# A change to a kernel

A Trainium2 kernel in raw Bass. Each change is traced through the code before it is run; then its result is given, and at the end why.

## The inputs

From the reference program:

~~~python
D_MODEL = 1024
BATCH = 1
SEQ = 512
DEPTH = 1
GRID_W = 64
CTX_LEN = 256
HEAD_DIM = 64
NA_HEADS = 8
NA_WIDTH = NA_HEADS * HEAD_DIM
NA_WIN_H = 8
NA_WIN_W = 16
HY_WIDTH = D_MODEL // 2
HY_ORDER = 2
HY_SHORT = 3
HY_EMB = 33
HY_BANDS = (HY_EMB - 1) // 2
HY_FFN = 64
HY_FAST_DECAY = 0.3
HY_SLOW_DECAY = 1.5
HY_TARGET = 1e-2
HY_FILTER_SCALE = 0.008
HY_PROJ = (HY_ORDER + 1) * HY_WIDTH
FFN_HIDDEN = -(-(8 * D_MODEL) // (3 * 256)) * 256
N_MOD = 6
ROPE_THETA = 10000.0
RMS_EPS = 1e-6
NEG_INF = -1e30
IN_SPLITS = (NA_WIDTH, 2 * NA_WIDTH, 3 * NA_WIDTH, 3 * NA_WIDTH + HY_WIDTH,
             3 * NA_WIDTH + 2 * HY_WIDTH, 3 * NA_WIDTH + HY_PROJ, 3 * NA_WIDTH + HY_PROJ + D_MODEL)
IN_WIDTH = 3 * NA_WIDTH + HY_PROJ + 2 * D_MODEL
MEM_LEN = 256
EPS = 1e-6
MLA_HEADS = 8
Q_LORA = 384
KV_LORA = 256
D_NOPE = 64
D_ROPE = 32
D_QK = D_NOPE + D_ROPE
D_V = 64
MLA_WIDTH = MLA_HEADS * D_V
Q_BLOCK = 128
SSM_GROUPS = 32
SSM_GROUP_CH = 16
SSM_STATE = 64
DT_MIN = 1e-3
def setup_inputs(seed=0):
    out = dict(first_inputs(seed))
    for name, value in second_inputs(seed + 1).items():
        if name != "x":
            out[name + "_2"] = value
    return out
def setup_inputs(seed=0):
    import zlib
    import numpy as np
    out = dict(_drawn_inputs(seed))
    spreads = {}
    factors = {'norm1_g': 4.94,
     'norm2_g': 3.535,
     'na_rpb': 8.0,
     'norm_mix_g_2': 8.0,
     'q_a_norm_g_2': 8.0,
     'kv_a_norm_g_2': 8.0,
     'q_norm_g_2': 8.0,
     'k_norm_g_2': 8.0,
     'ssm_lambda_re_2': 64.0,
     'ssm_log_dt_2': 112.456,
     'ssm_b_re_2': 191.888,
     'ssm_b_im_2': 189.216,
     'ssm_c_re_2': 182.176,
     'ssm_c_im_2': 182.192,
     'b_glu_2': 64.0,
     'mem_norm_g_2': 8.0,
     'xq_norm_g_2': 8.0,
     'xk_norm_g_2': 8.0,
     'b_gate_2': 33.223,
     'norm_ffn_g_2': 3.737,
     'conv_b_2': 7.865,
     'ssm_lambda_im_2': 35.776}
    for name, (base, spread) in spreads.items():
        noise = np.random.default_rng([zlib.crc32(name.encode()), seed]).standard_normal(out[name].shape)
        drawn = base * np.exp(spread * noise) if base else spread * noise
        out[name] = __import__('jax').numpy.asarray(drawn.astype(out[name].dtype))
    for name, factor in factors.items():
        out[name] = (out[name] * factor).astype(out[name].dtype)
    return out
~~~

## The kernel

This version passes the check below. Parts that the changes do not touch are left out, as marked.

~~~python
import math
from contextlib import ExitStack
import numpy as np
import concourse.bass as bass
from concourse import mybir
F32 = mybir.dt.float32
F32R = mybir.dt.float32r
I32 = mybir.dt.int32
ALU = mybir.AluOpType
ACT = mybir.ActivationFunctionType
AX = mybir.AxisListType
P = 128
T = 512
TT = T // P
D = 1024
KD = D // P
CTX = 256
CT = CTX // P
HEADS = 8
# ... lines 20 to 31 left out
DQK, DNOPE, DROPE, DV = 96, 64, 32, 64
# ... lines 33 to 36 left out
RING = 4
# ... lines 38 to 61 left out
FIRST = {}
NS = 0
for _name, _n in STAGES:
    FIRST[_name] = NS
# ... lines 66 to 68 left out
X_AT, RAW_AT, RHIGH_AT, RLOW_AT, HHIGH_AT, HLOW_AT, W = 0, 8, 16, 24, 32, 40, 48
# ... lines 70 to 82 left out
def build(nc, a, out, STOP=99, dumps=None):
    ctx = ExitStack()
    with ctx:
        def at(name, tile, tiles, dtype=F32, width=512):
            return nc.alloc_sbuf_tensor_at(name, [P, tiles, width], dtype, offset=BASE + tile * TILE_BYTES)
# ... lines 88 to 94 left out
        bank = ctx.enter_context(nc.psum_tensor("bank", [P, 8, 512], F32))
# ... lines 96 to 165 left out
        mem_in = at("mem_in", W + 12, 8, width=CTX)
        hm_high = at("hm_high", W + 0, 8, F32R, CTX)
        hm_low = at("hm_low", W + 4, 8, F32R, CTX)
        kx = at("kx", W + 8, 4, width=CTX)
# ... lines 170 to 173 left out
        xq = at("xq", W + 18, 4)
        u_ssm = at("u_ssm", W + 22, 4)
        cmask = at("cmask", W + 26, 1)
        cq_high = at("cq_high", W + 28, 3, F32R)
# ... lines 178 to 184 stand in the diff
        k_head = [kh[:, i] for i in range(4)] + [kh2[:, i] for i in range(4)]
        v_mla = at("v_mla", W + 8, 4)
        rope2 = at("rope2", W + 32, 2)
        rope_w = at("rope_w", W + 34, 2)
        rope_a = at("rope_a", W + 27, 1)
        pos_i = at("pos_i", W + 27, 1, I32)
        att3 = dict(p=at("att3_p", W + 44, 2), pt=at("att3_pt", W + 46, 2))
# ... lines 192 to 213 left out
        slot_used = sem("slot_used")
# ... lines 215 to 223 left out
        norm_squared, norm_summed, norm_mean, norm_root, norm_scaled, norm_rounded, norm_done = (
            sem("norm_" + s) for s in ("squared", "summed", "mean", "root", "scaled", "rounded", "done"))
        att_scored, att_biased, att_exp, att_turned, att_copied, att_copied2, att_summed, att_scaled = (
            sem("att_" + s) for s in ("scored", "biased", "exp", "turned", "copied", "copied2", "summed", "scaled"))
        y_rounded, y_split = sem("y_rounded"), sem("y_split")
        in_copied = sem("in_copied")
        heads_squared, heads_summed, heads_log, heads_root, heads_done = (
            sem("heads_" + s) for s in ("squared", "summed", "log", "root", "done"))
# ... lines 232 to 235 left out
        def norm(name, tiles, width, size, gains, shifts=None, outs=None, split=None, scratch=W + 40, ready=None):
# ... lines 237 to 268 left out
        NORM = {}
# ... lines 270 to 272 left out
            squares += len(n["tiles"])
            outputs += len(n["tiles"])
            rounds += len(n["tiles"]) if n["split"] else 0
            n["done"] = outputs
            NORM[n["name"]] = n
        def norm_scalar(act, *names):
            def squares(n):
                w, r = n["width"], n["rows"]
                for k, t in enumerate(n["tiles"]):
                    i = n["squares"] + k
                    if n["ready"]:
                        act.wait_ge(n["ready"][0], n["ready"][1] + k + 1)
                    if i >= 2:
                        act.wait_ge(norm_summed, i - 1)
                    nc.scalar.activation(n["sq"][0:r, i % 2, 0:w], t, ACT.Square, scale=float(n["size"]) ** -0.5) \
                      .then_inc(norm_squared, 1)
            norms = [NORM[name] for name in names]
            squares(norms[0])
            for n, later in zip(norms, norms[1:] + [None]):
                if later:
                    squares(later)
                w, r = n["width"], n["rows"]
                act.wait_ge(norm_summed, n["squares"] + len(n["tiles"]))
                if n["index"] >= 2:
                    act.wait_ge(norm_done, NORMS[n["index"] - 2]["done"])
                nc.scalar.activation(n["root"][0:r, 0, 0:w], bank[0:r, n["bank"], 0:w], ACT.Ln, bias=v_("eps", 0, 1, 0, r)) \
                  .then_inc(norm_mean, 1)
                act.wait_ge(norm_mean, n["index"] + 1)
                nc.scalar.activation(n["root"][0:r, 0, 0:w], n["root"][0:r, 0, 0:w], ACT.Exp, scale=-0.5) \
                  .then_inc(norm_root, 1)
                if n["split"]:
                    for k in range(len(n["tiles"])):
                        act.wait_ge(norm_scaled, n["rounds"] + k + 1)
                        shift = n["shifts"][k] if n["shifts"] else v_("zero")
                        nc.scalar.activation(n["split"][0][k], n["t"][0:r, k % 2, 0:w], ACT.Identity,
                                             bias=shift).then_inc(norm_rounded, 1)
        def norm_tensor(pe, n):
            w, r = n["width"], n["rows"]
            if n["index"] >= 2:
                pe.wait_ge(norm_mean, n["index"] - 1)
            for k in range(len(n["tiles"])):
                i = n["squares"] + k
                pe.wait_ge(norm_squared, i + 1)
                nc.tensor.matmul(bank[0:r, n["bank"], 0:w], ones[0:r, 0:r], n["sq"][0:r, i % 2, 0:w],
                                 start=(k == 0), stop=(k == len(n["tiles"]) - 1)).then_inc(norm_summed, 1)
        def norm_vector(dve, link, n):
            w, r = n["width"], n["rows"]
            m = len(n["tiles"])
            dve.wait_ge(norm_root, n["index"] + 1)
            root = n["root"][0:r, 0, 0:w]
            if not n["split"]:
                for k in range(m):
                    nc.vector.scalar_tensor_tensor(out=n["outs"][k], in0=n["tiles"][k], scalar=n["gains"][k], in1=root,
                                                   op0=ALU.mult, op1=ALU.mult).then_inc(norm_done, 1)
                dve.wait_ge(norm_done, n["done"])
                return
            for k in range(m + 1):
                if k < m:
                    if k >= 2:
                        dve.wait_ge(norm_done, n["outputs"] + k - 1)
                    nc.vector.scalar_tensor_tensor(out=n["t"][0:r, k % 2, 0:w], in0=n["tiles"][k], scalar=n["gains"][k],
                                                   in1=root, op0=ALU.mult, op1=ALU.mult).then_inc(norm_scaled, 1)
                if k >= 1:
                    j = k - 1
                    dve.wait_ge(norm_rounded, n["rounds"] + j + 1)
                    shift = n["shifts"][j] if n["shifts"] else v_("zero")
                    nc.vector.scalar_tensor_tensor(out=n["split"][1][j], in0=n["t"][0:r, j % 2, 0:w], scalar=shift,
                                                   in1=n["split"][0][j], op0=ALU.add, op1=ALU.subtract).then_inc(norm_done, 1)
            dve.wait_ge(norm_done, n["done"])
        def group(tiles, width, rows, gain, scratch, ready):
            i = len(GROUPS)
# ... lines 344 to 353 stand in the diff
            def squares(g):
                act.wait_ge(in_copied, g["ready"])
                for k, t in enumerate(g["tiles"]):
                    i = 4 * g["index"] + k
                    if i >= 2:
                        act.wait_ge(heads_summed, i - 1)
                    nc.scalar.activation(g["sq"][0:g["rows"], i % 2, 0:g["width"]], t, ACT.Square,
                                         scale=float(g["rows"]) ** -0.5).then_inc(heads_squared, 1)
            squares(GROUPS[lo])
            for g in GROUPS[lo:hi]:
                if g["index"] + 1 < hi:
                    squares(GROUPS[g["index"] + 1])
                i, w, r = g["index"], g["width"], g["rows"]
                root = g["root"][0:r, :, 0:w]
                act.wait_ge(heads_summed, 4 * i + 4)
                if i:
                    act.wait_ge(heads_done, 4 * i)
                nc.scalar.activation(root, bank[0:r, g["bank"]:g["bank"] + 4, 0:w], ACT.Ln,
                                     bias=v_("eps", 0, 1, 0, r)).then_inc(heads_log, 1)
                act.wait_ge(heads_log, i + 1)
                nc.scalar.activation(root, root, ACT.Exp, scale=-0.5).then_inc(heads_root, 1)
        def heads_tensor(pe, lo, hi):
            for g in GROUPS[lo:hi]:
                if g["index"] >= 2:
                    pe.wait_ge(heads_log, g["index"] - 1)
                for k in range(4):
                    i, w, r = 4 * g["index"] + k, g["width"], g["rows"]
                    pe.wait_ge(heads_squared, i + 1)
                    nc.tensor.matmul(bank[0:r, g["bank"] + k, 0:w], ones[0:r, 0:r], g["sq"][0:r, i % 2, 0:w],
                                     start=True, stop=True).then_inc(heads_summed, 1)
        def heads_vector(dve, lo, hi):
            for g in GROUPS[lo:hi]:
                dve.wait_ge(heads_root, g["index"] + 1)
                for k, t in enumerate(g["tiles"]):
                    nc.vector.scalar_tensor_tensor(out=t, in0=t, scalar=g["gain"], in1=g["root"][0:g["rows"], k, 0:g["width"]],
                                                   op0=ALU.mult, op1=ALU.mult).then_inc(heads_done, 1)
        ATT = []
# ... lines 391 to 402 left out
        ATT1 = len(ATT)
# ... lines 404 to 410 left out
        ATT2 = len(ATT)
        for h in range(HEADS):
            for t in range(TT):
                w = (t + 1) * P
                ATT.append(dict(
                    at=att3, q=qh[0:DQK, h, t * P:t * P + P], k=k_head[h][0:DQK, 0:w], table=cmask[:, 0, T - w:T], width=w,
                    scale=float(DQK) ** -0.5, q2=None,
# ... lines 418 to 427 left out
        ATT_Y = {0: (0, 0), ATT1: (2, 8), ATT2: (0, 12)}
# ... lines 429 to 432 left out
        def att_tensor(pe, lo, hi):
            def scores(n):
                s = ATT[n]
                if n >= 2:
# ... lines 437 to 443 stand in the diff
                mm.then_inc(att_scored, 1)
            def turn(n):
                s = ATT[n]
                keys, near = len(s["values"]), s["near"]
                pe.wait_ge(att_scaled, n + 1)
                if n >= 1:
                    pe.wait_ge(att_copied, n)
                if s["seconds"] >= 1:
                    pe.wait_ge(att_copied2, s["seconds"])
                for i in range(keys):
                    b, c = (4, i) if i < near else (5, i - near)
                    mm = nc.tensor.transpose(bank[:, b, c * P:(c + 1) * P], s["at"]["p"][:, n % 2, i * P:(i + 1) * P], ident[:, :])
                mm.then_inc(att_turned, 1)
            def weigh(n):
                s = ATT[n]
                keys, near, tile, r = len(s["values"]), s["near"], s["tile"], s["rows"]
                pe.wait_ge(att_copied, n + 1)
                if keys > near:
                    pe.wait_ge(att_copied2, s["seconds_done"])
                if tile >= 2:
                    pe.wait_ge(y_split, ATT_Y[lo][1] + tile - 1)
                dv = s["values"][0].shape[1]
                for i in range(keys):
                    mm = nc.tensor.matmul(bank[r:r + dv, 6 + tile % 2, s["queries"]], s["values"][i],
                                          s["at"]["pt"][:, n % 2, i * P:(i + 1) * P], start=(i == 0), stop=(i == keys - 1))
                mm.then_inc(att_summed, 1)
            scores(lo)
            scores(lo + 1)
            for n in range(lo, hi + 1):
                if n + 2 < hi:
                    scores(n + 2)
                if n < hi:
                    turn(n)
                if n > lo:
                    weigh(n - 1)
        def att_scalar(act, lo, hi, between=None):
            branch, before = ATT_Y[lo]
            def exps(n):
                s = ATT[n]
                act.wait_ge(att_biased, n + 1)
                if n >= 2:
                    act.wait_ge(att_scaled, n - 1)
                j = n % 2
                neg = att_neg[:, j:j + 1]
                near = s["at"]["p"][:, j, 0:s["width"]]
                e = nc.scalar.activation(near, near, ACT.Exp, bias=neg, accum_out=att_sums[:, 2 * j:2 * j + 1])
                if s["q2"] is not None:
                    e = nc.scalar.activation(s["at"]["p"][:, j, T:T + CTX], bank[:, 2 + j, 0:CTX], ACT.Exp,
                                             bias=neg, accum_out=att_sums[:, 2 * j + 1:2 * j + 2])
                e.then_inc(att_exp, 1)
            def copied(n):
                s = ATT[n]
                keys, near = len(s["values"]), s["near"]
                if keys > near:
                    act.wait_ge(att_turned, n + 1)
                    if n >= 2:
                        act.wait_ge(att_summed, n - 1)
                    nc.scalar.activation(s["at"]["pt"][:, n % 2, near * P:keys * P], bank[:, 5, 0:(keys - near) * P],
                                         ACT.Copy).then_inc(att_copied2, 1)
            def rounded(n):
                c = last_of_tile(n, lo, hi)
                if c is not None:
                    act.wait_ge(att_summed, n + 1)
                    nc.scalar.activation(y_high[:, 4 * branch + c], bank[:, 6 + c % 2], ACT.Copy).then_inc(y_rounded, 1)
            exps(lo)
            for n in range(lo, hi):
                if n + 1 < hi:
                    exps(n + 1)
                if between:
                    between(n)
                if n > lo:
                    copied(n - 1)
                rounded(n - 2)
            copied(hi - 1)
            rounded(hi - 2)
            rounded(hi - 1)
        def att_vector(dve, link, lo, hi, between=None):
            branch, before = ATT_Y[lo]
# ... lines 522 to 534 left out
                link(nc.vector.tensor_tensor_reduce(s["at"]["p"][:, j, 0:w], bank[:, j, 0:w], s["table"], s["scale"], start,
                                                    ALU.add, ALU.max, att_max[:, 2 + j:3 + j]))
# ... lines 537 to 549 left out
            def copied(n):
# ... lines 551 to 555 left out
                nc.vector.tensor_copy(s["at"]["pt"][:, n % 2, 0:near * P], bank[:, 4, 0:near * P]).then_inc(att_copied, 1)
            def split(n):
                c = last_of_tile(n, lo, hi)
                if c is not None:
                    dve.wait_ge(y_rounded, before + c + 1)
                    nc.vector.tensor_tensor(y_low[:, 4 * branch + c], bank[:, 6 + c % 2], y_high[:, 4 * branch + c],
                                            ALU.subtract).then_inc(y_split, 1)
# ... lines 563 to 575 left out
            dve.wait_ge(y_split, before + 4)
        def product(o, w_high, w_low, a_high, a_low, start, stop):
            nc.tensor.matmul(o, w_high, a_high, start=start, stop=False)
            nc.tensor.matmul(o, w_high, a_low, start=False, stop=False)
# ... lines 580 to 587 stand in the diff
        def split_high(act, n, it=0):
            if isinstance(it, int) and n >= NS:
                return
            act.wait_ge(raw_loaded[n % RING], 16 * (n // RING + 1) + it * 16)
            if n >= RING:
                act.wait_ge(slot_used, it * 4 + (n - RING + 1))
            nc.scalar.activation(ring_high[:, n % RING], raw[:, n % RING], ACT.Copy).then_inc(high_ready, 1)
        H = [(h_high[:, k], h_low[:, k]) for k in range(8)]
        HC = [(hc_high[:, k], hc_low[:, k]) for k in range(8)]
        HM = [(hm_high[:, k], hm_low[:, k]) for k in range(8)]
# ... lines 598 to 609 left out
        up_gate, up_prod, up_rounded, up_low, up_centre, up_conv = (
            sem("up_" + s) for s in ("gate", "prod", "rounded", "low", "centre", "conv"))
        mem_loaded, mask_loaded, mla_roped, pos_loaded, rope_arg, rope_sin = (
            sem(s) for s in ("mem_loaded", "mask_loaded", "mla_roped", "pos_loaded", "rope_arg", "rope_sin"))
# ... lines 614 to 619 left out
        IN_MEM, IN_IN2, IN_QB, IN_K, IN_V = 6, 20, 28, 36, 40
# ... lines 621 to 623 left out
        def _(sp):
            def load(position, index):
                sp.dma_start(raw[:, position], a["stream"][bass.ds(index, 1)].rearrange("a p n -> (a p) n")) \
                  .then_inc(raw_loaded[position], 16)
# ... lines 628 to 639 left out
        def _(pool):
# ... lines 641 to 653 left out
            pool.wait_ge(y_split, 16)
            pool.wait_ge(s5_powers, 1)
            for s in range(ST):
# ... lines 657 to 666 left out
                first = link.mark(tt(t0, low_im, high_im, ALU.mult))
                link.mark(tt(e_im, low_re, high_im, ALU.mult))
                second = link.mark(tt(t1, low_im, high_re, ALU.mult))
                link.wait(first)
# ... lines 671 to 678 left out
        def _(act):
            copy = nc.scalar.activation
# ... lines 681 to 707 left out
            for j in range(4):
# ... lines 709 to 711 left out
                copy(k_plain[:, j], bank[:, j], ACT.Copy).then_inc(qkv_copied, 1)
                copy(kc[:, j], bank[:, 4 + j, 0:CTX], ACT.Copy).then_inc(qkv_copied, 1)
            for j in range(4):
                split_high(act, FIRST["v"] + j + 2)
            act.wait_ge(slot_used, FIRST["v"] + 4)
            for t in range(TT):
                copy(v_tok[:, t], bank[:, t], ACT.Copy).then_inc(qkv_copied, 1)
            for t in range(CT):
                copy(vc[:, t], bank[:, 4 + t], ACT.Copy).then_inc(qkv_copied, 1)
# ... lines 721 to 729 left out
            def next_loads(n):
                load_late(n + LATE_RING - 1)
                h = n // TT + 1
                if n % TT == 1 and 2 <= h < HEADS:
                    act.wait_ge(att_biased, TT * (h - 1))
                    act.dma_start(bias1[:, h % 2], a["bias"][h]).then_inc(bias_loaded[h % 2], 16)
            att_scalar(act, 0, ATT1, next_loads)
            act.wait_ge(y_split, 4)
# ... lines 738 to 740 left out
            for i in range(2):
                act.wait_ge(arg_ready, i + 1)
                copy(hid[0:FW, i], arg[0:FW, 0], ACT.Sin).then_inc(hid_ready, 1)
            for n in range(2):
                for f in range(4):
# ... lines 746 to 748 left out
                    copy(spec[n][:, 4 + f], bank[:, b + 1], ACT.Copy, scale=1.0 / T).then_inc(k_copied, 1)
            act.dma_start(dft[:, :, :], a["dft2"]).then_inc(dft_loaded, 16)
            with act.Fori(0, 3) as part:
                for j in range(4):
                    n = FIRST["hyena_in"] + j
                    split_high(act, n + 2, part)
                    act.wait_ge(slot_used, part * 4 + (n + 1))
# ... lines 756 to 758 left out
            for n in range(2):
                for t in range(TT):
                    act.wait_ge(z_turned, 4 * n + t + 1)
                    copy(z_tok[:, t], bank[:, t], ACT.Copy).then_inc(z_copied, 1)
            act.wait_ge(y_made, 8)
            act.dma_start(x[:, :, :], a["x"]).then_inc(x_loaded, 16)
            for c in range(4):
                act.wait_ge(z_done, 4 + c + 1)
                copy(y_high[:, 4 + c], hyz[:, c], ACT.Copy).then_inc(y_rounded, 1)
            def merge_scalar(stage, branches, tiles, bias):
                with act.Fori(0, branches) as b:
                    for p in range(4):
                        q = 4 * (p % 2)
                        for i in range(2):
# ... lines 773 to 775 left out
                            act.wait_ge(slot_used, b * 12 + (n + 1))
                            act.wait_ge(merge_added, b * 8 + (tiles + g + 3))
                            shift = vec[:, bass.ds(b * 8 + (bias + g), 1)] if bias is not None else v_("zero")
                            copy(sig[:, i], bank[:, q + i], ACT.Sigmoid, bias=shift).then_inc(merge_sig, 1)
                        split_high(act, FIRST[stage] + 3 * p + 4, b * 3)
                        for i in range(2):
                            g = 2 * p + i
                            act.wait_ge(merge_added, b * 8 + (tiles + g + 5))
                            copy(m_high[:, g], merged[:, g], ACT.Copy).then_inc(merge_rounded, 1)
# ... lines 785 to 788 left out
            def down_splits(stage):
                for half in range(2):
                    n = FIRST[stage] + 11 * half
                    split_high(act, n + 2)
                    with act.Fori(0, 2) as i:
                        for j in range(4):
                            split_high(act, n + 1 + j + 2, i)
                    split_high(act, n + 11)
                    split_high(act, n + 12)
            merge_scalar("merge1", 2, 0, None)
            splits("out1")
            norm_scalar(act, "n_x2")
            with act.Fori(0, 11) as i:
                for q in range(2):
                    n = FIRST["up1"] + 2 * q
                    split_high(act, n + 2, i)
                    act.wait_ge(slot_used, i * 4 + (n + 1))
                    act.wait_ge(up_prod, i * 2 + (q + 1))
                    copy(ff_s[:, q], bank[:, 2 * q], ACT.Silu).then_inc(up_gate, 1)
                    split_high(act, n + 3, i)
                    act.wait_ge(up_prod, i * 2 + (q + 3))
                    copy(hid_high[:, bass.ds(i * 2 + q, 1)].rearrange("p a n -> p (a n)"), ff_p[:, q], ACT.Copy) \
                        .then_inc(up_rounded, 1)
            down_splits("down1")
            act.wait_ge(slot_used, FIRST["down1"] + 22)
# ... lines 814 to 825 stand in the diff
                split_high(act, FIRST["mem_v"] + j + 2)
            act.wait_ge(slot_used, FIRST["mem_v"] + 4)
            for t in range(CT):
                copy(vx[:, t], bank[:, 4 + t], ACT.Copy).then_inc(in_copied, 1)
            dests = [cq[:, i] for i in range(3)] + [ckv[:, i] for i in range(2)] + [kr[64:96, 0]] \
                + [xq[:, i] for i in range(4)] + [u_ssm[:, i] for i in range(4)]
# ... lines 832 to 853 stand in the diff
            for h in range(HEADS):
                copy(k_head[h][0:DNOPE], bank[64 * (h % 2):64 * (h % 2) + 64, h // 2], ACT.Copy).then_inc(in_copied, 1)
            split_high(act, n + 3)
            act.wait_ge(slot_used, n + 2)
            for t in range(TT):
                copy(v_mla[:, t], bank[:, 4 + t], ACT.Copy).then_inc(in_copied, 1)
# ... lines 860 to 869 stand in the diff
                act.dma_start(bmat[:, 4 * half:4 * half + 4], a["ssm_b"][half]).then_inc(s5_b, 16)
            act.dma_start(cmat[:, :, :], a["ssm_c"]).then_inc(s5_c, 16)
            for i in range(4):
                act.wait_ge(s5_y, i + 1)
                copy(gy[:, i], gy[:, i], ACT.Gelu_apprx_tanh).then_inc(s5_gelu, 1)
            act.wait_ge(s5_gelu, 4)
            for c in range(4):
                copy(gy_high[:, c], gy[:, c], ACT.Copy).then_inc(glu_rounded, 1)
            for c in range(4):
                n = FIRST["glu"] + c // 2
                if c % 2 == 0:
                    split_high(act, n + 2)
                    act.wait_ge(slot_used, n + 1)
                if c >= 2:
                    act.wait_ge(glu_prod, c - 1)
                copy(gsig[:, c % 2], bank[:, c], ACT.Sigmoid, bias=v_("b_glu", c)).then_inc(glu_sig, 1)
                act.wait_ge(glu_prod, c + 1)
                copy(y_high[:, 4 + c], gprod[:, c % 2], ACT.Copy).then_inc(y_rounded, 1)
            merge_scalar("merge2", 3, 16, VECTOR_AT["b_gate"][0])
            splits("out2")
            norm_scalar(act, "n_ffn")
            with act.Fori(0, 11) as i:
                for q in range(2):
                    n = FIRST["up2"] + 2 * q
                    for g, dst in ((0, ff_a), (1, ff_v)):
                        split_high(act, n + 2 + g, i)
                        act.wait_ge(slot_used, i * 4 + (n + 1 + g))
                        if g == 0:
                            act.wait_ge(up_prod, i * 2 + (22 + q + 1))
                        wc, bc = VECTOR_AT["conv_w"][0] + 88 + 22 * g + q, VECTOR_AT["conv_b"][0] + 22 * g + q
                        copy(dst[:, q], bank[:, 2 * q + g], ACT.Identity, scale=vec[:, bass.ds(i * 2 + wc, 1)],
                             bias=vec[:, bass.ds(i * 2 + bc, 1)]).then_inc(up_centre, 1)
                    act.wait_ge(up_conv, i * 4 + (4 + 2 * q + 1))
                    copy(ff_s[:, q], ff_a[:, q], ACT.Silu).then_inc(up_gate, 1)
                    act.wait_ge(up_prod, i * 2 + (22 + q + 3))
                    copy(hid_high[:, bass.ds(i * 2 + q, 1)].rearrange("p a n -> p (a n)"), ff_p[:, q], ACT.Copy) \
# ... lines 906 to 912 left out
        def _(pe):
            mm = nc.tensor.matmul
            pe.wait_ge(first_loaded, 48)
            norm_tensor(pe, NORM["n_x1"])
# ... lines 917 to 927 stand in the diff
                ready(n)
                pe.wait_ge(qkv_copied, j + 1)
                tile_product(bank[:, j], n % RING, 0, H)
                tile_product(bank[:, 4 + j, 0:CTX], n % RING, 0, HC).then_inc(slot_used, 1)
            pe.wait_ge(qkv_copied, 12)
            def token_major(stage, groups):
                for i in range(4):
                    n = FIRST[stage] + i
# ... lines 936 to 942 left out
                    last.then_inc(slot_used, 1)
            token_major("v", [(t, (h_high, h_low), t) for t in range(TT)] + [(4 + t, (hc_high, hc_low), t) for t in range(CT)])
            pe.wait_ge(qkv_copied, 18)
            pe.wait_ge(rope_done, 8)
            att_tensor(pe, 0, ATT1)
            pe.wait_ge(filt_loaded, 16 * 5)
            pe.wait_ge(y_split, 4)
# ... lines 950 to 970 left out
            with pe.Fori(0, 3) as part:
                for j in range(4):
# ... lines 973 to 975 left out
                    tile_product(bank[:, j], n % RING, 0, H).then_inc(slot_used, 1)
# ... lines 977 to 1000 left out
            def merge_tensor(stage, branches, tiles):
                with pe.Fori(0, branches) as b:
                    for p in range(4):
                        q = 4 * (p % 2)
                        for i in range(2):
                            n = FIRST[stage] + 3 * p + i
                            pe.wait_ge(low_ready, b * 12 + (n + 1))
                            pe.wait_ge(merge_added, b * 8 + (tiles + 2 * p + i + 1))
                            tile_product(bank[:, q + i], n % RING, 0, H).then_inc(slot_used, 1)
                        n = FIRST[stage] + 3 * p + 2
# ... lines 1011 to 1013 left out
                        for i in range(2):
                            last = tile_product(bank[:, q + 2 + i], n % RING, 4 * i, ys)
                        last.then_inc(slot_used, 1)
            def out_tensor(stage, tiles):
                with pe.Fori(0, 2) as i:
                    for j in range(4):
                        n = FIRST[stage] + j
# ... lines 1021 to 1035 stand in the diff
                        pe.wait_ge(low_ready, wait)
                        for kk in range(2):
                            ah, al = hidden(kk)
# ... lines 1039 to 1041 left out
                        last.then_inc(slot_used, 1)
                    base = FIRST[stage] + 11 * half
                    one(base, lambda kk: (hid_high[:, kk], hid_low[:, kk]), base + 1, True, False)
                    with pe.Fori(0, 2) as i:
                        for j in range(4):
                            def tiles(kk, j=j):
                                k = bass.ds(i * 8 + (2 * (1 + j) + kk), 1)
                                return tuple(t[:, k].rearrange("p a n -> p (a n)") for t in (hid_high, hid_low))
                            one(base + 1 + j, tiles, i * 4 + (base + 1 + j + 1), False, False)
                    for m in (9, 10):
                        one(base + m, lambda kk, m=m: (hid_high[:, 2 * m + kk], hid_low[:, 2 * m + kk]), base + m + 1,
                            False, m == 10)
            pe.wait_ge(y_split, 8)
            merge_tensor("merge1", 2, 0)
# ... lines 1056 to 1102 stand in the diff
            ready(n + 1)
            for t in range(TT):
                for k in range(2):
                    s = slice(t * P, (t + 1) * P)
                    wh, wl = (r[:, (n + 1) % RING, k * 512:k * 512 + 512] for r in (ring_high, ring_low))
# ... lines 1108 to 1114 stand in the diff
            def s5_output(s):
                pe.wait_ge(s5_states, s + 1)
                i = s // 4
# ... lines 1118 to 1138 left out
            for j in range(2):
                n = FIRST["glu"] + j
                ready(n)
                for i in range(2):
                    last = tile_product(bank[:, 2 * j + i], n % RING, 4 * i, GY)
                last.then_inc(slot_used, 1)
            pe.wait_ge(y_split, 20)
            merge_tensor("merge2", 3, 16)
# ... lines 1147 to 1154 stand in the diff
        def _(dve):
            link = Chain(dve, dve_step)
            tt, ts, stt = nc.vector.tensor_tensor, nc.vector.tensor_scalar, nc.vector.scalar_tensor_tensor
# ... lines 1158 to 1168 left out
            dve.sem_inc(up_prod, 2)
            dve.sem_inc(up_conv, 4)
# ... lines 1171 to 1262 left out
            for c in range(4):
                dve.wait_ge(y_rounded, 4 + c + 1)
                tt(y_low[:, 4 + c], hyz[:, c], y_high[:, 4 + c], ALU.subtract).then_inc(y_split, 1)
            dve.wait_ge(y_split, 8)
            def merge_vector(stage, branches, tiles):
                link(nc.vector.memset(merged[:, :, :].rearrange("p a n -> p (a n)"), 0.0))
                start = link.count
                with dve.Fori(0, branches) as b:
                    link.count = start + b * 8
                    for p in range(4):
                        q = 4 * (p % 2)
                        dve.wait_ge(slot_used, b * 12 + (FIRST[stage] + 3 * p + 3))
                        for i in range(2):
                            g = 2 * p + i
                            dve.wait_ge(merge_sig, b * 8 + (tiles + g + 1))
                            link(tt(mprod[:, i], sig[:, i], bank[:, q + 2 + i], ALU.mult))
                            tt(merged[:, g], merged[:, g], mprod[:, i], ALU.add).then_inc(merge_added, 1)
                        for i in range(2):
                            g = 2 * p + i
                            dve.wait_ge(merge_rounded, b * 8 + (tiles + g + 1))
                            tt(m_low[:, g], merged[:, g], m_high[:, g], ALU.subtract).then_inc(merge_low, 1)
                link.count = start + branches * 8
                dve.wait_ge(merge_low, tiles + branches * 8)
            def add_to_x(k, b, gate):
                xk = x[:, k] if isinstance(k, int) else x[:, bass.ds(k, 1)].rearrange("p a n -> p (a n)")
# ... lines 1288 to 1291 left out
            def out_vector(stage, gate):
                with dve.Fori(0, 2) as i:
                    for j in range(4):
                        dve.wait_ge(slot_used, i * 4 + (FIRST[stage] + j + 1))
                        add_to_x(i * 4 + j, j, gate).then_inc(out_added, 1)
            def down_vector(stage, gate):
                for half in range(2):
                    dve.wait_ge(slot_used, FIRST[stage] + 11 * (half + 1))
# ... lines 1300 to 1304 left out
            norm_vector(dve, link, NORM["n_x2"])
            with dve.Fori(0, 11) as i:
                for q in range(2):
                    hidden = bass.ds(i * 2 + q, 1)
                    dve.wait_ge(up_gate, i * 2 + (q + 1))
                    dve.wait_ge(slot_used, i * 4 + (FIRST["up1"] + 2 * q + 2))
                    tt(ff_p[:, q], ff_s[:, q], bank[:, 2 * q + 1], ALU.mult).then_inc(up_prod, 1)
# ... lines 1312 to 1314 left out
                    dve.wait_ge(up_low, i * 2 + (q + 1))
            down_vector("down1", 40)
            norm_vector(dve, link, NORM["n_final"])
            norm_vector(dve, link, NORM["n_mem"])
            norm_vector(dve, link, NORM["n_mix"])
            def s5v(i, n=16):
                return s5[:, 16 * i:16 * i + n]
            LOG2E, LN2_HIGH, LN2_LOW = 1.4426950408889634, 0.693359375, -2.12194440e-4
            def exact_exp(dst, src, whole, rest, poly):
                bias = MAGIC + 127.0
# ... lines 1325 to 1355 left out
            link(tt(s5v(FRE), s5v(FRE), s5v(DEN), ALU.mult))
            link(tt(s5v(FIM), s5v(AIM), lr, ALU.mult))
# ... lines 1358 to 1366 stand in the diff
            dve.wait_ge(slot_used, FIRST["q_b"] + 4)
            value, whole = rope_w[64:96, 0], rope_w[64:96, 1]
            angle = rope_a[64:96, 0]
            link(nc.vector.tensor_copy(value, pos_i[64:96, 0]))
            link(ts(value, value, v_("inv_freq", 0, 1, 64, 96), None, ALU.mult))
            reduce_angle(value, whole, angle).then_inc(rope_arg, 1)
            dve.wait_ge(rope_sin, 1)
            link(ts(rope2[64:96, 1], rope2[64:96, 1], v_("rope_sign", 0, 1, 64, 96), None, ALU.mult))
# ... lines 1375 to 1391 stand in the diff
                if k < low_bits:
                    re, im = (powers[:, r].rearrange("p (a n) -> p a n", a=ST) for r in range(2))
# ... lines 1394 to 1420 left out
                link(ts(pi, npi, 2.0, None, ALU.mult))
                link(nc.vector.tensor_copy(pr, npr))
# ... lines 1423 to 1431 stand in the diff
            for s in range(ST):
                e_re, e_im = tab[:, 2 * (s % 2)], tab[:, 2 * (s % 2) + 1]
# ... lines 1434 to 1479 left out
            for c in range(4):
# ... lines 1481 to 1483 left out
                tt(y_low[:, 4 + c], gprod[:, c % 2], y_high[:, 4 + c], ALU.subtract).then_inc(y_split, 1)
            dve.wait_ge(y_split, 20)
# ... lines 1486 to 1489 left out
            with dve.Fori(0, 11) as i:
                link.count = start + i * 4
                for q in range(2):
                    hidden = bass.ds(i * 2 + q, 1)
                    for g, dst in ((0, ff_a), (1, ff_v)):
# ... lines 1495 to 1498 left out
                        stt(out=dst[:, q, 2:T], in0=bank[:, 2 * q + g, 0:T - 2], scalar=vec[:, bass.ds(i * 2 + w0, 1)],
                            in1=dst[:, q, 2:T], op0=ALU.mult, op1=ALU.add).then_inc(up_conv, 1)
                    dve.wait_ge(up_conv, i * 4 + (4 + 2 * q + 2))
                    dve.wait_ge(up_gate, i * 2 + (22 + q + 1))
                    tt(ff_p[:, q], ff_s[:, q], ff_v[:, q], ALU.mult).then_inc(up_prod, 1)
# ... lines 1504 to 1670 left out
~~~

## The check

Each version is built for the chip and then run in the instruction-level simulator with its race detector on. The run must end, and the outputs must be finite and agree with the reference within bounds. A version can fail by a data race, a semaphore race, a deadlock, NaN or inf, wrong values, a read of memory that it has not written, or a refusal by the build. The simulator fills memory that was never written with NaN and refuses most reads of bytes that still belong to an earlier tile. The race detector takes semaphore waits and drains, with what follows from them, as order. Queue order serves between TensorE's matmuls and transposes, except in the row-tile case below; on another engine it does not order a compute instruction's write after an earlier compute instruction's read, whatever the distance. It also counts as data races, when nothing orders them, two engines on one PSUM bank and 32-partition quadrant, reads included; two matmuls from different row tiles of one tiling mode into one bank and quadrant; and two Pool instructions in which different Q7 cores both read or both write the same 16 partitions, the cores being counted from each operand's start partition. A wait on an engine's compute instruction covers its earlier compute instructions. Most reads of SBUF or PSUM bytes last written under another tensor's name are refused, padding included.

## Change 1, to the kernel above

~~~diff
--- before.py
+++ after.py
@@ -178,7 +178,7 @@
         cq_low = at("cq_low", W + 31, 3, F32R)
         ckv_high = at("ckv_high", W + 40, 2, F32R)
         ckv_low = at("ckv_low", W + 42, 2, F32R)
-        att2 = dict(p=at("att2_p", W + 0, 2, width=768), pt=at("att2_pt", W + 3, 2, width=768))
+        att2 = dict(p=at("att2_p", W + 28, 2, width=CTX), pt=at("att2_pt", W + 29, 2, width=CTX))
         qh = at("qh", W + 0, 8)
         kh = at("kh", W + 12, 4)
         kh2 = at("kh2", W + 18, 4)
@@ -344,10 +344,10 @@
             GROUPS.append(dict(index=i, tiles=tiles, width=width, rows=rows, gain=v_(gain, 0, 1, 0, rows), ready=ready,
                                bank=4 * (i % 2), sq=at(f"heads{i}_sq", scratch, 2), root=at(f"heads{i}_root", scratch + 2, 4)))
         GROUPS = []
-        group([kx[:, i] for i in range(4)], CTX, P, "xk", W + 28, 4)
-        group([xq[:, i] for i in range(4)], T, P, "xq", W + 28, 12 + 4)
+        group([kx[:, i] for i in range(4)], CTX, P, "xk", W + 44, 4)
+        group([xq[:, i] for i in range(4)], T, P, "xq", W + 44, 12 + 4)
         for i in (0, 4):
-            group([qh[0:DQK, i + j] for j in range(4)], T, DQK, "q_norm", W + 40, 48)
+            group([qh[0:DQK, i + j] for j in range(4)], T, DQK, "q_norm", W + 44, 28)
         for i in (0, 4):
             group([k_head[i + j][0:DQK] for j in range(4)], T, DQK, "k_norm", W + 40, 48)
         def heads_scalar(act, lo, hi):
@@ -437,7 +437,7 @@
                     pe.wait_ge(att_biased, n - 1)
                     pe.wait_ge(att_exp, n - 1)
                 if n >= ATT2 and (n - ATT2) % TT == 0:
-                    pe.wait_ge(mla_roped, (n - ATT2) // TT * 2 + 2)
+                    pe.wait_ge(mla_roped, HEADS + (n - ATT2) // TT + 1)
                 mm = nc.tensor.matmul(bank[:, n % 2, 0:s["width"]], s["q"], s["k"], start=True, stop=True)
                 if s["q2"] is not None:
                     mm = nc.tensor.matmul(bank[:, 2 + n % 2, 0:CTX], s["q2"], s["k2"], start=True, stop=True)
@@ -580,8 +580,10 @@
             return nc.tensor.matmul(o, w_low, a_high, start=False, stop=stop)
         def block_of(position, k, n=P):
             return ring_high[:, position, k * P:k * P + n], ring_low[:, position, k * P:k * P + n]
-        def tile_product(o, position, first, acts, stop_all=True):
+        def tile_product(o, position, first, acts, each=None):
             for k, (ah, al) in enumerate(acts):
+                if each:
+                    each(k)
                 wh, wl = block_of(position, first + k)
                 mm = product(o, wh, wl, ah, al, k == 0, k == len(acts) - 1)
             return mm
@@ -814,12 +816,15 @@
             act.dma_start(mem_in[:, :, :], a["mem"]).then_inc(mem_loaded, 16)
             act.dma_start(cmask[:, 0], a["cmask"]).then_inc(mask_loaded, 16)
             act.dma_start(pos_i[64:96, 0], a["positions"].partition_broadcast(DROPE)).then_inc(pos_loaded, 16)
-            norm_scalar(act, "n_final")
             act.wait_ge(mem_loaded, 16)
-            norm_scalar(act, "n_mem", "n_mix")
+            norm_scalar(act, "n_final", "n_mem")
+            split_high(act, FIRST["mem_k"] + 2)
+            split_high(act, FIRST["mem_k"] + 3)
+            norm_scalar(act, "n_mix")
             for j in range(4):
                 n = FIRST["mem_k"] + j
-                split_high(act, n + 2)
+                if j >= 2:
+                    split_high(act, n + 2)
                 act.wait_ge(slot_used, n + 1)
                 copy(kx[:, j], bank[:, j, 0:CTX], ACT.Copy).then_inc(in_copied, 1)
             for j in range(4):
@@ -832,22 +837,28 @@
             act.wait_ge(norm_done, NORM["n_mem"]["done"])
             for j, dst in enumerate(dests):
                 n = FIRST["in2"] + j
-                split_high(act, n + 2)
+                if j != 7:
+                    split_high(act, n + 2)
                 act.wait_ge(slot_used, n + 1)
                 src = bank[64:96, j % 4] if j == 5 else bank[:, j % 4]
                 copy(dst, src, ACT.Copy).then_inc(in_copied, 1)
+                if j == 6:
+                    split_high(act, n + 3)
+                    norm_scalar(act, "n_cq", "n_ckv")
             for i in range(2):
                 act.wait_ge(s5_arg, i + 1)
                 copy(s5[:, 16 * (6 + i):16 * (7 + i)], s5[:, 16 * 5:16 * 6], ACT.Sin).then_inc(s5_sin, 1)
-            heads_scalar(act, 0, 2)
-            att_scalar(act, ATT1, ATT2)
-            norm_scalar(act, "n_cq", "n_ckv")
             for j in range(4):
                 n = FIRST["q_b"] + j
                 split_high(act, n + 2)
                 act.wait_ge(slot_used, n + 1)
                 for i in range(2):
                     copy(qh[0:DQK, 2 * j + i], bank[0:DQK, (2 * j + i) % 4], ACT.Copy).then_inc(in_copied, 1)
+            for i in range(2):
+                act.wait_ge(rope_arg, i + 1)
+                copy(rope2[64:96, 1 - i], rope_a[64:96, 0], ACT.Sin).then_inc(rope_sin, 1)
+            heads_scalar(act, 0, 4)
+            att_scalar(act, ATT1, ATT2)
             n = FIRST["kv_b"]
             split_high(act, n + 2)
             act.wait_ge(slot_used, n + 1)
@@ -860,10 +871,7 @@
             for h in range(HEADS):
                 copy(k_head[h][64:96], kr[64:96, 0], ACT.Copy).then_inc(in_copied, 1)
             act.wait_ge(in_copied, IN_KR)
-            for i in range(2):
-                act.wait_ge(rope_arg, i + 1)
-                copy(rope2[64:96, 1 - i], rope_a[64:96, 0], ACT.Sin).then_inc(rope_sin, 1)
-            heads_scalar(act, 2, 6)
+            heads_scalar(act, 4, 6)
             att_scalar(act, ATT2, ATT3)
             act.wait_ge(y_split, 16)
             for half in range(2):
@@ -917,11 +925,13 @@
             norm_tensor(pe, NORM["n_ctx"])
             def ready(n):
                 pe.wait_ge(low_ready, n + 1)
-            pe.wait_ge(norm_done, NORM["n_x1"]["done"])
+            def normalised(name):
+                n = NORM[name]
+                return lambda k: pe.wait_ge(norm_done, n["done"] - len(n["tiles"]) + k + 1)
             for j in range(4):
                 n = FIRST["q"] + j
                 ready(n)
-                tile_product(bank[:, j], n % RING, 0, H).then_inc(slot_used, 1)
+                tile_product(bank[:, j], n % RING, 0, H, None if j else normalised("n_x1")).then_inc(slot_used, 1)
             pe.wait_ge(norm_done, NORM["n_ctx"]["done"])
             for j in range(4):
                 n = FIRST["k"] + j
@@ -1021,15 +1031,19 @@
                         pe.wait_ge(low_ready, i * 4 + (n + 1))
                         pe.wait_ge(out_added, i * 4 + (tiles + j + 1))
                         tile_product(bank[:, j], n % RING, 0, M_).then_inc(slot_used, 1)
-            def up_tensor(stage, freed, before, each):
-                with pe.Fori(0, 11) as i:
+            def up_tensor(stage, name, freed, before, each):
+                def four_slots(i, first):
                     for q in range(2):
                         for g in range(2):
                             n = FIRST[stage] + 2 * q + g
                             pe.wait_ge(low_ready, i * 4 + (n + 1))
                             if g == 0:
                                 pe.wait_ge(freed, i * (2 * each) + (before + each * (q + 1)))
-                            tile_product(bank[:, 2 * q + g], n % RING, 0, H).then_inc(slot_used, 1)
+                            tile_product(bank[:, 2 * q + g], n % RING, 0, H, first if q == g == 0 else None) \
+                                .then_inc(slot_used, 1)
+                four_slots(0, normalised(name))
+                with pe.Fori(1, 11) as i:
+                    four_slots(i, None)
             def down_tensor(stage):
                 for half in range(2):
                     def one(n, hidden, wait, start, stop):
@@ -1056,47 +1070,44 @@
             pe.wait_ge(merge_low, 16)
             out_tensor("out1", 0)
             norm_tensor(pe, NORM["n_x2"])
-            pe.wait_ge(norm_done, NORM["n_x2"]["done"])
-            up_tensor("up1", up_prod, 0, 1)
+            up_tensor("up1", "n_x2", up_prod, 0, 1)
             pe.wait_ge(up_low, 22)
             down_tensor("down1")
             pe.wait_ge(out_added, 4 + 16)
             norm_tensor(pe, NORM["n_final"])
             norm_tensor(pe, NORM["n_mem"])
-            norm_tensor(pe, NORM["n_mix"])
-            pe.wait_ge(norm_done, NORM["n_mix"]["done"])
             for j in range(4):
                 n = FIRST["mem_k"] + j
                 ready(n)
-                tile_product(bank[:, j, 0:CTX], n % RING, 0, HM).then_inc(slot_used, 1)
+                tile_product(bank[:, j, 0:CTX], n % RING, 0, HM, None if j else normalised("n_mem")).then_inc(slot_used, 1)
+            norm_tensor(pe, NORM["n_mix"])
             token_major("mem_v", [(4 + t, (hm_high, hm_low), t) for t in range(CT)])
             for j in range(14):
                 n = FIRST["in2"] + j
                 ready(n)
                 pe.wait_ge(in_copied, j + 1 if j < 4 else IN_MEM + j - 3)
-                tile_product(bank[:, j % 4], n % RING, 0, H).then_inc(slot_used, 1)
-            pe.wait_ge(in_copied, IN_IN2)
-            heads_tensor(pe, 0, 2)
-            pe.wait_ge(heads_done, 8)
-            att_tensor(pe, ATT1, ATT2)
-            pe.wait_ge(y_split, 12)
-            norm_tensor(pe, NORM["n_cq"])
-            norm_tensor(pe, NORM["n_ckv"])
+                tile_product(bank[:, j % 4], n % RING, 0, H, None if j else normalised("n_mix")).then_inc(slot_used, 1)
+                if j == 7:
+                    norm_tensor(pe, NORM["n_cq"])
+                    norm_tensor(pe, NORM["n_ckv"])
             pe.wait_ge(norm_done, NORM["n_ckv"]["done"])
             for j in range(4):
                 n = FIRST["q_b"] + j
                 ready(n)
                 for i in range(2):
                     h = 2 * j + i
-                    if h >= 4:
-                        pe.wait_ge(in_copied, IN_IN2 + h - 3)
+                    pe.wait_ge(in_copied, IN_IN2 + h - 3)
                     for k, (ah, al) in enumerate(CQ):
                         wh, wl = block_of(n % RING, 3 * i + k, DQK)
                         last = product(bank[0:DQK, h % 4], wh, wl, ah, al, k == 0, k == 2)
                 last.then_inc(slot_used, 1)
+            pe.wait_ge(in_copied, IN_QB)
+            heads_tensor(pe, 0, 4)
+            pe.wait_ge(heads_done, 16)
+            att_tensor(pe, ATT1, ATT2)
+            pe.wait_ge(y_split, 12)
             n = FIRST["kv_b"]
             ready(n)
-            pe.wait_ge(in_copied, IN_QB)
             for m in range(4):
                 last = tile_product(bank[:, m], n % RING, 2 * m, CKV)
             last.then_inc(slot_used, 1)
@@ -1108,7 +1119,7 @@
                     last = product(bank[:, 4 + t], ckv_high[:, k, s], ckv_low[:, k, s], wh, wl, k == 0, k == 1)
             last.then_inc(slot_used, 1)
             pe.wait_ge(in_copied, IN_V)
-            heads_tensor(pe, 2, 6)
+            heads_tensor(pe, 4, 6)
             pe.wait_ge(in_copied, IN_KR)
             att_tensor(pe, ATT2, ATT3)
             pe.wait_ge(y_split, 16)
@@ -1147,8 +1158,7 @@
             pe.wait_ge(merge_low, 16 + 24)
             out_tensor("out2", 16)
             norm_tensor(pe, NORM["n_ffn"])
-            pe.wait_ge(norm_done, NORM["n_ffn"]["done"])
-            up_tensor("up2", up_conv, 0, 2)
+            up_tensor("up2", "n_ffn", up_conv, 0, 2)
             pe.wait_ge(up_low, 44)
             down_tensor("down2")
         @block.vector
@@ -1358,9 +1368,6 @@
             link(tt(s5v(WH), s5v(ARE), li, ALU.mult))
             link(tt(s5v(FIM), s5v(FIM), s5v(WH), ALU.subtract))
             link(tt(s5v(FIM), s5v(FIM), s5v(DEN), ALU.mult))
-            heads_vector(dve, 0, 2)
-            dve.wait_ge(mask_loaded, 16)
-            att_vector(dve, link, ATT1, ATT2)
             norm_vector(dve, link, NORM["n_cq"])
             norm_vector(dve, link, NORM["n_ckv"])
             dve.wait_ge(pos_loaded, 16)
@@ -1375,17 +1382,23 @@
             link(ts(value, angle, math.pi / 2, None, ALU.add))
             reduce_angle(value, whole, angle).then_inc(rope_arg, 1)
             dve.wait_ge(rope_sin, 2)
-            heads_vector(dve, 2, 6)
-            dve.wait_ge(heads_done, 24)
+            heads_vector(dve, 0, 4)
+            dve.wait_ge(heads_done, 16)
             def rotate(count, head):
                 link(nc.vector.stream_shuffle(value, head, mask=MASK_SWAP))
                 link(tt(value, value, rope2[64:96, 1], ALU.mult))
                 link(tt(whole, head, rope2[64:96, 0], ALU.mult))
                 tt(head, value, whole, ALU.add).then_inc(mla_roped, 1)
                 dve.wait_ge(mla_roped, count + 1)
+            def rotate_query(n):
+                if (n - ATT1) % 2 == 0:
+                    rotate((n - ATT1) // 2, qh[64:96, (n - ATT1) // 2])
+            dve.wait_ge(mask_loaded, 16)
+            att_vector(dve, link, ATT1, ATT2, rotate_query)
+            heads_vector(dve, 4, 6)
+            dve.wait_ge(heads_done, 24)
             for h in range(2):
-                rotate(2 * h, qh[64:96, h])
-                rotate(2 * h + 1, k_head[h][64:96])
+                rotate(HEADS + h, k_head[h][64:96])
             def double(k):
                 pr, pi, npr, npi = s5v(PR), s5v(PI_), s5v(NPR), s5v(NPI)
                 low_bits = LOW.bit_length() - 1
@@ -1423,9 +1436,7 @@
             def rotate_ahead(n):
                 h, t = divmod(n - ATT2, TT)
                 if h + 2 < HEADS and t == 0:
-                    rotate(2 * h + 4, qh[64:96, h + 2])
-                if h + 2 < HEADS and t == 2:
-                    rotate(2 * h + 5, k_head[h + 2][64:96])
+                    rotate(HEADS + h + 2, k_head[h + 2][64:96])
                 if t % 2 and (n - ATT2) // 2 < T.bit_length() - 1:
                     double((n - ATT2) // 2)
             att_vector(dve, link, ATT2, ATT3, rotate_ahead)
~~~

### Trace

1. The diff, hunk by hunk.
- att2: `p` moves to W+28 and `pt` to W+29, width CTX (one 2 KiB tile each). It leaves W+0.
- Groups: xk and xq scratch goes to W+44, q_norm to W+44 with ready 28; k_norm stays at W+40.
- Scores of the third attention wait `mla_roped` for `HEADS + h + 1`.
- `tile_product` gets `each(k)`, called before each k step.
- ACT: n_final and n_mem are paired; mem_k splits 2 and 3 move ahead of n_mix.
- ACT in2 loop: split in2+9 and `norm_scalar(act, "n_cq", "n_ckv")` move into trip j == 6. The two s5 `Sin` copies stay after the loop. q_b, the rope sines and four head groups come before att2; two groups remain after.
- PE: `normalised` gives per-tile waits on `norm_done`; `up_tensor` peels trip 0; n_mix norm goes after mem_k; n_cq and n_ckv norms go after in2 tile 7; q_b and heads 0 to 3 go before att2.
- DVE: heads and att2 move behind n_cq, n_ckv and rope; query rotation moves into att2, key rotation stays for att3.

2. att2 addresses. `cq_high` is W+28..30, so p and pt lie over it. Its readers are the q_b matmuls. ACT copies qh only after `act.wait_ge(slot_used, n + 1)`, heads_squared follows those copies, and DVE enters att2 after `heads_done` 16. So all reads of `cq_high` precede the first write of att2_p. `qh` at W+0..7 no longer meets att2. Closed by the slot_used wait.

3. Head scratch at W+44: sq W+44..45, root W+46..49. ckv at W+40..43 is left alone, which q_norm needs now because kv_b runs later. What else lies at W+48..49 is not printed, so nothing is concluded there. k_norm at W+40 runs after kv_b, whose completion precedes `in_copied` IN_V. Rope2 at W+32 lies over `cq_low` W+31..33; its Sin copies follow the q_b slot_used waits on ACT.

4. Ready 28 for q_norm: mem 6, in2 14, q_b 8 gives 28 = IN_QB. q_b head h waits `IN_IN2 + h - 3`: h=0 gives 17, so in2 copies through j=10 are done. Banks h % 4 in q_b collide with in2 banks j % 4: in2 j=10 used bank 2, j=11 bank 3, j=12 bank 0, j=13 bank 1. Tile j is copied at count 6+j+1. Head 0, bank 0, needs j=12, count 19. Does 17 suffice? Counts 17..20 cover j=10..13, so 17 does not cover j=12 by itself. But `ready(n)` for q_b+0 waits its low half, made from the split issued at ACT j=12 (n+2 = in2+14), before the j=12 copy. That split alone does not order the copy. The preceding wait on `NORM["n_ckv"]["done"]` concerns ACT trip 6, earlier still. So head 0 can write bank 0 while ACT reads it for j=12.

5. Correction check on step 4: in the passing code the same product needed IN_IN2 complete. Here for h=0 the value is IN_IN2 - 3 = 20 - 3 = 17, printed as `pe.wait_ge(in_copied, IN_IN2 + h - 3)`. With h=3 it is 20. For h=0 the preceding occupant of bank 0 is j=12, whose copy makes count 19. The margin is two copies short, so a PSUM conflict is possible if that point is reached. Head 1, bank 1, waits 18 while j=13 makes 20: short as well. Heads 4 to 7 wait 21 to 24, that is qh copies 0 to 3 respectively, which is right.

6. mem_k reorder on PE and ACT. Splits mem_k+2 and +3 need slot_used of mem_k-1 and mem_k-0 in count form, that is only down1 slots. PE mem_k tiles then have their rings, and wait only on n_mem. ACT n_mix squares need PE's n_mix sums, which follow mem_k; mem_k needs nothing from ACT after those splits. No cycle. The norm bank numbers are not printed, so n_mix beside mem_v in banks 4 and 5 is not judged.

7. `normalised` per tile: n_mix has 8 tiles, so k=0 waits done-7 and k=7 waits done. DVE's low write k follows `norm_rounded`, so both halves are covered. `up_tensor` trip 0 uses i=0, then `pe.Fori(1, 11)` runs i=1..10; waits `i * 4 + (n + 1)` continue without a gap. Closed.

8. ACT at in2 j=6. Splits: j=6 issues in2+8 then in2+9; j=7 none; j=8 issues in2+10. The sequence is unbroken. Split in2+9 waits slot_used in2+6, tile 5, met. PE reaches its two norms after tile 7, whose ring was split at j=5. Its sums need squares and the `norm_mean` count of an earlier norm, which is met by then. So ACT gets through squares, `Ln` and `Exp` of n_cq.

9. Can ACT leave that norm? cq goes out as `cq_high` and `cq_low`, and the q_b products take CQ as high/low pairs, so n_cq is a split norm. ACT then stops at `act.wait_ge(norm_scaled, n["rounds"] + k + 1)` for k=0. That increment comes from DVE's `scalar_tensor_tensor` in `norm_vector(dve, link, NORM["n_cq"])`.

10. Where is DVE then? Its order is n_mix, the s5 block, then n_cq. The s5 block ends with `link(tt(s5v(FIM), s5v(AIM), lr, ALU.mult))` and `s5v(WH) = s5v(ARE) * li`, with AIM and ARE made from the imaginary and real parts of a discretised pole. Those need the sine and cosine that ACT writes in slots 6 and 7, `copy(s5[:, 16 * (6 + i):16 * (7 + i)], s5[:, 16 * 5:16 * 6], ACT.Sin).then_inc(s5_sin, 1)`. Both angles pass through slot 5, so the second also has to follow the first Sin. DVE's own `s5_sin` wait is in left-out lines, but the data flow puts it ahead of the printed FIM line.

11. Closing the cycle. ACT issues the s5 Sin copies only after the whole in2 loop, j=13 included. ACT sits in trip j=6 waiting for DVE's n_cq. DVE sits before n_cq waiting for `s5_sin`. Could anything else raise `s5_sin`? The only printed increments are those two copies. Could ACT skip on? Each engine has its own instruction stream, and its waits block that stream in order. PE meanwhile does tiles 8 and 9, then blocks on tile 10, whose split ACT has not issued. Nothing moves. Before the change n_cq stood after the Sin copies on ACT, so DVE's order was served.

12. Remaining: `mla_roped` counts are 8 queries in att2 (trips 0, 2, ..., 14 give h = 0..7), then HEADS+h keys; the scores wait for head h is 8+h+1, met by key h. `rotate_query` uses rope2 after `rope_sin` 2. These close.

13. Weighing: the cycle of steps 9 to 11 is met on every schedule in in2, before the q_b bank conflict of step 4 can be reached, since q_b waits for n_ckv. The forecast is a deadlock: ACT waits on `norm_scaled`, DVE on `s5_sin`.

Verdict before the run: it deadlocks (chance of passing: 3 in 100).

### Result

The version deadlocked.

~~~text
DeadlockException: Deadlock detected!
simulate(): machine quiescent with 21 timeline(s) still parked — deadlock:
  core 0 I-10255: parked on SemWait { wait: SyncWait { sync_type: semaphore, id: 192, ant_name: Some("s5_sin"), wait_mode: sem_ge_imm, wait_value: Some(1), wait_reg: None }, receive_overhead_ns: 7 }
  core 0 I-12086: parked on SemWait { wait: SyncWait { sync_type: semaphore, id: 115, ant_name: Some("low_ready"), wait_mode: sem_ge_reg, wait_value: None, wait_reg: Some("SP_tmp_232") }, receive_overhead_ns: 0 }
  core 0 I-1749: parked on SemWait { wait: SyncWait { sync_type: semaphore, id: 132, ant_name: Some("norm_scaled"), wait_mode: sem_ge_imm, wait_value: Some(41), wait_reg: None }, receive_overhead_ns: 8 }
[cut]
~~~

## Trying a fix

Steps 9 to 11 found it: `s5_sin` 1 is DVE's wait, `norm_scaled` 41 ACT's; the cut list's register wait is secondary. With DVE's order kept, the Sin copies must precede n_cq on ACT. The move also lost an `in_copied` wait before it, and step 4's q_b banks need `IN_IN2`.

~~~diff
--- before.py
+++ after.py
@@ -845,8 +845,9 @@
                 if j == 6:
                     split_high(act, n + 3)
+                    for i in range(2):
+                        act.wait_ge(s5_arg, i + 1)
+                        copy(s5[:, 16 * (6 + i):16 * (7 + i)], s5[:, 16 * 5:16 * 6], ACT.Sin).then_inc(s5_sin, 1)
+                    act.wait_ge(in_copied, IN_MEM + j + 1)
                     norm_scalar(act, "n_cq", "n_ckv")
-            for i in range(2):
-                act.wait_ge(s5_arg, i + 1)
-                copy(s5[:, 16 * (6 + i):16 * (7 + i)], s5[:, 16 * 5:16 * 6], ACT.Sin).then_inc(s5_sin, 1)
             for j in range(4):
                 n = FIRST["q_b"] + j
@@ -1097,5 +1098,5 @@
                 for i in range(2):
                     h = 2 * j + i
-                    pe.wait_ge(in_copied, IN_IN2 + h - 3)
+                    pe.wait_ge(in_copied, IN_IN2 + max(h - 3, 0))
                     for k, (ah, al) in enumerate(CQ):
                         wh, wl = block_of(n % RING, 3 * i + k, DQK)
~~~

ACT now serves both angles before it waits for `norm_scaled`, so DVE reaches n_cq. The count 13 covers ACT's own copies of cq and ckv through j == 6. Heads 0 to 3 wait for 20, which covers the copies of banks 0 and 1; heads 4 to 7 keep 21 to 24. None of these waits needs later work. The unprinted norm banks and scratch places, W+48 and W+49 included, remain the chief risk. Chance of passing: 66 in 100.

The patched version passed the check.

The run confirms that the handshake closes; it was not run on a chip. The patch cures the fault. DVE's n_cq stays behind the s5 block, as in the change, so ACT issues the in2 splits from trip j == 8 on only after that block. Whether count 13 is needed rests on the left-out `ready` of the two norms, and 20 is more than head 0 needs on bank 0 (19) and head 2 on bank 2 (17).

## Why change 1 failed

Each engine runs its own stream in order, so two streams stop for good when each waits for an instruction that stands behind the other's wait. The run bears this out: ACT waits at `norm_scaled` 41 for DVE's n_cq, and DVE waits at `s5_sin` 1 for ACT's Sin copies. Before the change ACT did the Sin copies first, matching DVE. A chip would hang too: the Trainium skill's hang page lists an unsatisfiable set of semaphore waits as a cause.

The trace in hindsight. Steps 9 to 11 decided it.

Steps 4 and 5 name a second fault, which the run did not reach: heads 0 and 1 wait two copies short. Head 2 waits 19, and bank 2's last copy (j=10) makes 17; head 3 waits 20 against 18. So heads 2 and 3 were already covered.

The patched version lifts the waits for heads 0 to 2 to `IN_IN2`, so it lacks that second fault; no run shows the race itself. Step 10 rested on a left-out DVE wait, which the message supplies. Two more `s5v(FIM)` lines follow the lines that step 10 gives as the end of the s5 block; DVE's order is still as it says. Step 2 leaves out a reader of `cq_high`: DVE's `norm_vector` reads the high half to write the low one. Its closing wait on `norm_done` comes before att2 in DVE's stream, so the conclusion of step 2 holds. Steps 3 and 6 left places unjudged, and the patched version passed without touching them.

To carry over. When a handshake between two engines is moved earlier in one engine's stream, check that the partner's half comes before any wait of the partner that needs a later instruction of the first engine.
